# A change to a kernel

A Trainium2 kernel in raw Bass. Each change is traced through the code before it is run; then its result is given, and at the end why.

## The inputs

From the reference program:

~~~python
D_MODEL = 1024
BATCH = 1
SEQ = 512
DEPTH = 2
N_MIXERS = 2
N_LRU = (DEPTH + 1) // 2
N_FOX = DEPTH // 2
D_RNN = D_MODEL
LRU_BLOCKS = 16
LRU_BLOCK_DIM = D_RNN // LRU_BLOCKS
CONV_WIDTH = 4
LRU_C = 8.0
N_HEADS = 16
HEAD_DIM = D_MODEL // N_HEADS
Q_BLOCK = 128
D_FF = 4 * D_MODEL
EPS = 1e-6
NEG_INF = -1e30
N_A = DEPTH // 2
N_B = DEPTH - N_A
HEAD_DIM_2 = 64
N_HEADS_2 = D_MODEL // HEAD_DIM_2
N_META = 16
BLOCK = 128
PAD = BLOCK - N_META
D_DECAY_LORA = max(32, int(round(1.8 * D_MODEL ** 0.5 / 32)) * 32)
D_AAA_LORA = max(32, int(round(1.8 * D_MODEL ** 0.5 / 32)) * 32)
D_MV_LORA = max(32, int(round(1.3 * D_MODEL ** 0.5 / 32)) * 32)
D_GATE_LORA = max(32, int(round(0.6 * D_MODEL ** 0.8 / 32)) * 32)
D_FF_2 = int(math.ceil(8 * D_MODEL / 3 / 256)) * 256
CONV_WIDTH_2 = 3
GN_EPS = 64e-5
RMS_EPS = 1e-6
_drawn_inputs = setup_inputs
def setup_inputs(seed=0):
    out = dict(first_inputs(seed))
    for name, value in second_inputs(seed + 1).items():
        if name != "x":
            out[name + "_2"] = value
    return out
def setup_inputs(seed=0):
    import zlib
    import numpy as np
    out = dict(_drawn_inputs(seed))
    spreads = {}
    factors = {'mix_norm': 3.589,
     'lru_b_r': 4.889,
     'lru_b_i': 3.22,
     'fox_q_gain': 8.0,
     'fox_k_gain': 8.0,
     'norm_mix_g_2': 5.287,
     'norm_ffn_g_2': 5.079,
     'ffn_conv_b_2': 24.083,
     'rw_w1_2': 8.0,
     'rw_w2_2': 8.0,
     'rw_a0_2': 4.724,
     'rw_a1_2': 4.767,
     'rw_a2_2': 4.781,
     'rw_lnx_g_2': 64.0,
     'rw_lnx_b_2': 64.0,
     'kv_norm_g_2': 29.882,
     'final_norm_g_2': 8.089,
     'rw_kk_2': 2.825}
    for name, (base, spread) in spreads.items():
        noise = np.random.default_rng([zlib.crc32(name.encode()), seed]).standard_normal(out[name].shape)
        drawn = base * np.exp(spread * noise) if base else spread * noise
        out[name] = __import__('jax').numpy.asarray(drawn.astype(out[name].dtype))
    for name, factor in factors.items():
        out[name] = (out[name] * factor).astype(out[name].dtype)
    return out
~~~

## The kernel

This version passes the check below. Parts that the changes do not touch are left out, as marked.

~~~python
from contextlib import ExitStack
import concourse.bass as bass
from concourse import mybir
F32 = mybir.dt.float32
ALU = mybir.AluOpType
ACT = mybir.ActivationFunctionType
AX = mybir.AxisListType.X
P = 128
D = 1024
KT = D // P
SEQ = 512
META = 16
TOK = SEQ + META
HEADS = 16
HD = 64
# ... lines 16 to 26 left out
GW = 256
NB = 4
# ... lines 29 to 31 left out
        self.base = {}
    def add(self, name, readers):
        self.base[name] = len(self.readers)
        self.readers += readers
# ... lines 36 to 40 left out
        self.base = {}
    def add(self, name, units):
        self.base[name] = len(self.units)
        self.units += units
# ... lines 45 to 94 left out
def product(pe, k, name, rhs, ready, after=None, width=None):
# ... lines 96 to 99 left out
    for c, w in groups:
        nt = tiles(w)
        for k0 in range(0, nk, kc):
# ... lines 103 to 105 left out
            for j in range(nt):
# ... lines 107 to 110 left out
                for kk in range(nkk):
                    kt = k0 + kk
                    kp = min(P, rows - kt * P)
                    if first and j == 0:
                        ready(kt)
                    for h in range(2):
                        r = rhs(kt, h)
                        mm = pe.matmul(bank[0:m, h, 0:r.shape[1]], slot[0:kp, kk, j * P:j * P + m], r,
                                       start=kt == 0, stop=kt == nk - 1)
                if k0 + nkk == nk:
                    mm.then_inc(k.full, 1)
                elif j == nt - 1:
# ... lines 123 to 135 left out
def filled(eng, k, g):
    eng.wait_ge(k.full, g + 1)
def was_read(eng, k, g):
    if isinstance(g, tuple):
        eng.wait_ge(*g)
        return
    eng.wait_ge(k.read[k.psum.readers[g]], k.psum.read_out(g))
def freed(k, g, ins):
    ins.then_inc(k.read[k.psum.readers[g]], 1)
ONE, TWO, SEVEN, SIX, FOUR, FIVE, THREE = range(7)
class Steps:
    def __init__(self, sem, base):
        self.sem, self.base = sem, base
    def wait(self, eng, n):
        eng.wait_ge(self.sem, self.base + n)
def weight_steps(k, groups):
    k.n_weight_sums += 4 * groups
    return Steps(k.weight_summed, k.n_weight_sums - 4 * groups)
# ... lines 154 to 156 left out
def plan_seven(k, name, src, pairs, row0=0, nk=None, s1_apart=True):
    nk = nk or tiles(src.shape[0])
    norm, k.norm_due = k.norm_due, None
    one = ["act"] + ["dve"] * 6
    k.psum.add(name, one[:2])
    if norm:
        k.psum.add(norm, ["act"])
    k.psum.readers += one[2:] + one * (len(pairs) - 1)
    whole = nk <= KT
    k.sevens[name] = (pairs, nk, whole, norm)
    rows = src[row0 * P:(row0 + nk) * P, :]
    units = []
    for n, (c1, c2) in enumerate(pairs):
        def until(i):
            return ("full", seventh(k, name, n, i) + 1)
        if whole:
            for c, i in ((c1, SIX), (c2, FOUR)):
                units.append(([(0, P, 0, nk, GW, rows[:, c:c + GW].rearrange("(t p) n -> p t n", p=P))], until(i)))
        else:
            for c, odd, i in ((c1, 0, SIX if s1_apart else FIVE), (c1, 1, SIX), (c2, 0, SEVEN), (c2, 1, FOUR)):
                half = rows[:, c:c + GW].rearrange("(t q p) n -> q p t n", q=2, p=P)[odd]
                units.append(([(0, P, 0, nk // 2, GW, half)], until(i)))
    k.weights.add(name, units)
    return norm
def seventh(k, name, n, i):
    return k.psum.base[name] + 7 * n + i + (1 if k.sevens[name][3] and (n or i >= SEVEN) else 0)
# ... lines 183 to 185 left out
    if whole:
        a, b = (k.ring[:, (u + 2 * n + i) % RING] for i in range(2))
        return a[:, 0:nk:2, :], a[:, 1:nk:2, :], b[:, 0:nk:2, :], b[:, 1:nk:2, :]
    return [k.ring[:, (u + 4 * n + i) % RING, 0:nk // 2, :] for i in range(4)]
def block_landed(eng, k, name, n, block):
# ... lines 191 to 197 stand in the diff
        a11, a12, a21, a22 = weight_blocks(k, name, n)
        s1, s2, s4 = S
        stationary = {ONE: a11, TWO: a12, SEVEN: a21, SIX: s2, FOUR: a22, FIVE: a11 if s1 is None else s1, THREE: s4}
# ... lines 201 to 206 stand in the diff
            if i in (ONE, TWO):
                block_landed(pe, k, name, n, i)
            if i == SEVEN:
                summed.wait(pe, 4 * n + 1)
            if i == SIX:
                summed.wait(pe, 4 * n + 4)
            take(pe, k, seventh(k, name, n, i))
        todo = [ONE, TWO, SEVEN, SIX, FOUR, FIVE, THREE]
        if n == 0:
            todo = todo[2:]
            begin(ONE)
            begin(TWO)
            for kk in range(half):
                for i in (ONE, TWO):
                    ready(i, kk)
                    for j in range(2):
                        mm = multiply(i, j, kk)
                    if kk == half - 1:
                        mm.then_inc(k.full, 1)
            if norm:
                sum_squares(pe, k, norm)
        for i in todo:
            begin(i)
            for j in range(2):
                for kk in range(half):
                    if n == 0 and j == 0:
                        ready(i, kk)
                    mm = multiply(i, j, kk)
            mm.then_inc(k.full, 1)
def weight_sums(dve, k, name, n, S, summed, part):
    a11, a12, a21, a22 = weight_blocks(k, name, n)
    s1, s2, s4 = S
    N = 4 * n
    if part in (0, "a21"):
        for b in range(4):
            block_landed(dve, k, name, n, b)
        dve.tensor_tensor(a21, a11, a21, ALU.subtract).then_inc(summed.sem, 1)
    if part in (0, "s2"):
        if n:
            filled(dve, k, seventh(k, name, n - 1, SIX))
        summed.wait(dve, N + 1)
        dve.tensor_tensor(s2, a22, a21, ALU.subtract).then_inc(summed.sem, 1)
    if part == 1:
        if n:
            filled(dve, k, seventh(k, name, n - 1, THREE))
        summed.wait(dve, N + 2)
        dve.tensor_tensor(s4, a12, s2, ALU.subtract).then_inc(summed.sem, 1)
        if s1 is None:
            filled(dve, k, seventh(k, name, n, ONE))
        dve.tensor_tensor(a11 if s1 is None else s1, s2, a11, ALU.add).then_inc(summed.sem, 1)
def in_place(X, T, a, b, hw):
    return T[3][:, a:b, :] if len(T) > 3 else X[:, 2 * a:2 * b:2, hw:2 * hw]
def input_sums(dve, X, T, a, b, hw, parts, done, which=(0, 1, 2, 3)):
    b11, b12 = X[:, 2 * a:2 * b:2, 0:hw], X[:, 2 * a:2 * b:2, hw:2 * hw]
    b21, b22 = X[:, 2 * a + 1:2 * b:2, 0:hw], X[:, 2 * a + 1:2 * b:2, hw:2 * hw]
    t1, t2, t4 = (t[:, a:b, :] for t in T[:3])
    t3 = in_place(X, T, a, b, hw)
    for i in which:
        if i:
            parts.wait(dve, done + min(i, 2))
        o, x, y, op = ((t3, b22, b12, ALU.subtract), (t2, t3, b11, ALU.add), (t4, t2, b21, ALU.subtract),
                       (t1, b22, t2, ALU.subtract))[i]
        dve.tensor_tensor(o, x, y, op).then_inc(parts.sem, 1)
NEEDS = {SEVEN: 1, SIX: 2, FOUR: 3, FIVE: 4}
def keep_first(act, k, name, n, t, hw):
    g = seventh(k, name, n, ONE)
    filled(act, k, g)
    if n:
        was_read(act, k, seventh(k, name, n - 1, THREE))
    freed(k, g, act.copy(t, k.pp[g % NB][:, :, 0:hw]))
def combine(dve, k, name, n, t, u, hw, add, before=None, middle=None, late=None):
    before = before or (lambda e, q, w: None)
    def bank(i):
        g = seventh(k, name, n, i)
        filled(dve, k, g)
        return g, k.pp[g % NB][:, :, 0:hw]
    was_read(dve, k, seventh(k, name, n, ONE))
    before(dve, (0, 0), t)
    g, y = bank(TWO)
    add(dve, (0, 0), t, y, ALU.add, g)
    g, y = bank(SEVEN)
    freed(k, g, dve.tensor_tensor(u, t, y, ALU.add))
    was_read(dve, k, g)
    g, y = bank(SIX)
    link(dve, k, dve.tensor_tensor(u, u, y, ALU.add))
    freed(k, g, dve.tensor_tensor(t, t, y, ALU.add))
    was_read(dve, k, g)
    before(dve, (1, 0), u)
    before(dve, (1, 1), u)
    g, y = bank(FOUR)
    add(dve, (1, 0), u, y, ALU.subtract, g)
    g, y = bank(FIVE)
    add(dve, (1, 1), u, y, ALU.add, None)
    freed(k, g, dve.tensor_tensor(t, t, y, ALU.add))
    was_read(dve, k, g)
    if middle:
        middle(dve)
    if late:
        late(dve)
    before(dve, (0, 1), t)
    g, y = bank(THREE)
    add(dve, (0, 1), t, y, ALU.add, g)
# ... lines 309 to 315 left out
    k.psum, k.weights, k.products, k.n_used = Psum(), Weights(), {}, 0
# ... lines 317 to 319 left out
        def sem(name):
            return ctx.enter_context(nc.semaphore(name))
        k.sem = sem
        k.pp = [ctx.enter_context(nc.psum_tensor(f"pp{i}", [P, 2, 512], F32)) for i in range(NB)]
# ... lines 324 to 331 left out
        k.small = sb("small", [P, 64])
# ... lines 333 to 338 left out
        k.arena = sb("arena", [P, k.NA])
# ... lines 340 to 344 left out
        def work(at, *shape):
            n = 1
            for s in shape:
                n *= s
            assert at + n <= k.NW, (at, n, k.NW)
            v = k.arena[:, k.w0 + at:k.w0 + at + n]
            if len(shape) == 2:
                v = v.rearrange("p (a b) -> p a b", a=shape[0])
            if len(shape) == 3:
                v = v.rearrange("p (a b c) -> p a b c", a=shape[0], b=shape[1])
            return v
        k.work = work
# ... lines 357 to 373 left out
        k.weight_summed = sem("weights_summed")
# ... lines 375 to 411 left out
def link(dve, k, ins):
    k.n_step += 1
    ins.then_inc(k.step, 1)
# ... lines 415 to 482 left out
def load_later_inputs(sp, k):
# ... lines 484 to 489 left out
    sp.dma_start(k.small[0:HEADS, 48:49], k.A["fox_b_f"].rearrange("a n -> n a")).then_inc(k.rest_landed, 16)
# ... lines 491 to 500 left out
def make_constants(pool, k):
# ... lines 502 to 508 left out
    pool.memset(k.small[:, 40:41], EPS).then_inc(k.made, 1)
    pool.memset(k.small[:, 41:42], GN_EPS).then_inc(k.made, 1)
# ... lines 511 to 540 left out
        def keep(at, op, base, pattern, row, fill=0.0):
# ... lines 542 to 603 left out
    n, hw = k.norms[name]
# ... lines 605 to 613 left out
def turn_roots(pe, k, name, spans, tail=False):
# ... lines 615 to 623 left out
def keep_roots(dve, k, name, spans, tail=False):
# ... lines 625 to 639 left out
def root(act, k, name):
    g, hw = k.psum.base[name], k.norms[name][1]
    filled(act, k, g)
    freed(k, g, act.activation(halves(k.rs[:, 0:2 * hw]), k.pp[g % NB][:, :, 0:hw], ACT.Sqrt, bias=k.small[:, 40:41],
                               scale=1.0 / D))
def stage_scale(k, gains, t0, outs=None, square=False, late=False, last=False):
# ... lines 646 to 650 left out
    hw = W // 2
# ... lines 652 to 657 left out
    def scale(e, f):
        was_read(e, k, src[f])
        for gain, o, ready in zip(gains, outs, (k.h_ready, k.kvn_ready)):
            e.tensor_scalar(o[:, f, t0:TOK], k.x[:, f, t0:TOK], pcol(k, gain, f), None, ALU.mult).then_inc(ready, 1)
# ... lines 662 to 695 left out
    hw = (TOK - t0) // 2
    return lambda kt, h: src[:, kt, t0 + h * hw:t0 + (h + 1) * hw]
def h_wait(pe, k, base):
    return lambda kt: pe.wait_ge(k.h_ready, base + kt + 1)
def residual(k, name, t0, scaled=False):
    g = k.psum.base[name]
    hw = (TOK - t0) // 2
# ... lines 703 to 732 left out
def residual_adds(k, name, n, t0, hw, product=None, last=True):
    def quarter(q):
# ... lines 735 to 744 left out
    def add(e, q, w, y, op, g):
        x = quarter(q)
        ins = e.tensor_tensor(x, x, y, op)
        if g is None:
            ins.then_inc(k.x_written, 1)
        else:
            freed(k, g, ins)
        then(e, q)
    def add_scaled(e, q, w, y, op, g):
        x = quarter(q)
        ins = e.tensor_tensor(product, w, y, op)
# ... lines 756 to 761 left out
        ins = e.tensor_tensor(x, x, product, ALU.add)
        if last and q[1]:
            ins.then_inc(k.x_written, 1)
# ... lines 765 to 770 left out
def stage_lru(k):
    t0, hw = META, SEQ // 2
    w_in, w_out = k.A["lru_w_in"][0], k.A["lru_w_out"][0]
# ... lines 774 to 779 left out
    KH = KT // 2
    T_ = [k.ring[:, 0:KH, KT + i, 0:hw] for i in range(3)]
    S_ = [k.work(i * KH * GW, KH, GW) for i in range(3)]
# ... lines 783 to 786 left out
    xb, xc, r, i, T, gate = k.xb, k.xc, k.lr, k.li, k.lT, k.lgate
# ... lines 788 to 794 left out
    def pe(e):
# ... lines 796 to 808 left out
        def ready_out(i, kk):
            if i in (ONE, TWO):
                e.wait_ge(y_s, 2 * kk + i + 1)
            elif i in NEEDS:
                oin_s.wait(e, 4 * kk + NEEDS[i])
        product_seven(e, k, "lru_out", gate, S_, T_, hw, ready_out, osum_s)
    def act(e):
# ... lines 816 to 818 left out
        e.activation(le, la, ACT.Exp, scale=-1.0).then_inc(lam_s, 1)
# ... lines 820 to 832 left out
        for f in range(KT):
            e.activation(T[:, f, :], r[:, f, :], ACT.Tanh, scale=nc8[:, f:f + 1]).then_inc(ta, 1)
            e.wait_ge(ix_s, f + 1)
            e.activation(xc[:, f, :], r[:, f, :], ACT.Exp, scale=c16[:, f:f + 1]).then_inc(ta, 1)
            e.wait_ge(ta, 3 * f + 2)
            e.activation(r[:, f, :], r[:, f, :], ACT.Exp, scale=c8[:, f:f + 1]).then_inc(ta, 1)
        for f in range(KT):
            e.wait_ge(m2_s, f + 1)
            e.activation(T[:, f, :], T[:, f, :], ACT.Sqrt).then_inc(ms_s, 1)
# ... lines 842 to 847 left out
    def dve(e):
# ... lines 849 to 880 left out
        for f in range(KT):
            e.wait_ge(ta, 3 * f + 3)
            e.scalar_tensor_tensor(T[:, f, :], xc[:, f, :], 1.0, T[:, f, :], ALU.add, ALU.mult).then_inc(m2_s, 1)
# ... lines 884 to 893 left out
        for part in range(2):
            weight_sums(e, k, "lru_out", 0, S_, osum_s, part)
        gated(KT - 1)
        for n in range(2):
            before, add = residual_adds(k, "lru_out", n, t0, hw)
            combine(e, k, "lru_out", n, to, uo, hw, add, before,
                    middle=(lambda e: weight_sums(e, k, "lru_out", 1, S_, osum_s, 0)) if n == 0 else None,
                    late=(lambda e: weight_sums(e, k, "lru_out", 1, S_, osum_s, 1)) if n == 0 else None)
# ... lines 902 to 909 left out
def stage_mlp(k, l):
    t0, hw = META, SEQ // 2
# ... lines 912 to 917 left out
    NU, KU, KD = FF // (2 * GW), KT // 2, NF // 4
# ... lines 919 to 926 left out
    X = k.h[:, :, 1 + t0:1 + TOK]
# ... lines 928 to 933 left out
    def pe(e):
        def ready(i, kk):
            if i in (ONE, TWO):
                e.wait_ge(k.h_ready, hb + 2 * kk + i + 1)
            elif i in NEEDS:
                tu_s.wait(e, 4 * kk + NEEDS[i])
        def ready_a(i, kk):
            if i in (ONE, TWO):
                e.wait_ge(squared, kk + 1)
            elif i in NEEDS:
                td_s.wait(e, 4 * kk + NEEDS[i])
        def ready_b(i, kk):
            if i in (ONE, TWO):
                e.wait_ge(squared, NF // 4 + kk + 1)
# ... lines 948 to 950 left out
        product_seven(e, k, downs[0], hid_a, Sd, Td, hw, ready_a, down_s)
        product_seven(e, k, downs[1], hid_b, Sd, Td, hw, ready_b, down_sb)
    def pairs(p):
        return hid[:, 2 * p:2 * p + 2, :]
    def act(e):
        for n in range(NU):
            keep_first(e, k, up, n, t, hw)
# ... lines 958 to 961 left out
            was_read(e, k, seventh(k, up, n, THREE))
            e.activation(pairs(2 * n + 1), pairs(2 * n + 1), ACT.Relu).then_inc(relu, 1)
        for name in downs:
            for n in range(2):
                if n == 0:
                    was_read(e, k, seventh(k, *((up, NU - 1) if name == downs[0] else (downs[0], 1)), THREE))
                keep_first(e, k, name, n, t, hw)
    def dve(e):
        def up_add(n):
            def add(e, q, w, y, op, g):
                f = pair_tile(q, n)
                ins = e.tensor_tensor(hid[:, f:f + 2, q[1] * hw:(q[1] + 1) * hw], w, y, op)
                if g is None:
                    ins.then_inc(made, 1)
                else:
                    freed(k, g, ins)
            return add
        for n in range(NU):
            combine(e, k, up, n, t, u, hw, up_add(n),
                    middle=(lambda e: weight_sums(e, k, up, n + 1, Su, up_s, 0)) if n + 1 < NU else None)
            if n + 1 < NU:
                weight_sums(e, k, up, n + 1, Su, up_s, 1)
            if 0 < n <= NU // 2:
                for p in (2 * n - 2, 2 * n - 1):
                    e.wait_ge(squared, p + 1)
                    input_sums(e, hid_a, Td, p, p + 1, hw, td_s, 4 * p)
        for part in range(2):
            weight_sums(e, k, downs[0], 0, Sd, down_s, part)
        def inputs(which):
            e.wait_ge(squared, NF // 2)
            input_sums(e, hid_b, Td, 0, KD, hw, td_s, 4 * KD, which)
        for name, sums in zip(downs, (down_s, down_sb)):
            for n in range(2):
                before, add = residual_adds(k, name, n, t0, hw, product, last=name == downs[1])
                turn = name == downs[0] and n == 1
                combine(e, k, name, n, t, u, hw, add, before, middle=(lambda e: inputs((0, 1, 2))) if turn else None)
                if n == 0:
                    for part in range(2):
                        weight_sums(e, k, name, 1, Sd, sums, part)
                elif turn:
                    inputs((3,))
                    for part in range(2):
                        weight_sums(e, k, downs[1], 0, Sd, down_sb, part)
# ... lines 1005 to 1010 left out
def plan_tokens(k, name, src, cols, spans, readers):
    n = (len(spans) + 1) // 2
    units, groups = [], list(range(cols[0], cols[1], GW))
    k.psum.add(name, [readers[j % len(readers)] for j in range(n * len(groups))])
    done = k.psum.base[name]
    for c in groups:
        done += n
        units.append(([(0, P, 0, KT, GW, src[:, c:c + GW].rearrange("(t p) n -> p t n", p=P))], ("full", done)))
    k.weights.add(name, units)
    k.products[name] = (groups, spans, n)
def product_tokens(pe, k, name, stationary, ready):
    groups, spans, n = k.products[name]
    g, u = k.psum.base[name], k.weights.base[name]
    for c in groups:
        pe.wait_ge(k.w_landed[u % RING], k.weights.landed(u))
        for j, (a, b) in enumerate(spans):
            if j % 2 == 0:
                take(pe, k, g)
            for kt in range(KT):
                ready(kt)
                mm = pe.matmul(k.pp[g % NB][0:b - a, j % 2, 0:GW], stationary(kt, a, b), k.ring[:, u % RING, kt, 0:GW],
                               start=kt == 0, stop=kt == KT - 1)
            if j % 2 or j == len(spans) - 1:
                mm.then_inc(k.full, 1)
                g += 1
        u += 1
def read_tokens(k, name, eng, me, v, scales):
    groups, spans, n = k.products[name]
    g = k.psum.base[name]
    for c in range(len(groups)):
        for j in range(0, len(spans), 2):
            if k.psum.readers[g] == me:
                filled(eng, k, g)
                for h, (a, b) in enumerate(spans[j:j + 2]):
                    m = b - a
                    o, i, by = v[0:m, j + h, c * GW:(c + 1) * GW], k.pp[g % NB][0:m, h, 0:GW], scales[0:m, j + h:j + h + 1]
                    if me == "act":
                        op = eng.activation(o, i, ACT.Copy, scale=by)
                    else:
                        op = eng.tensor_scalar(o, i, by, None, ALU.mult)
                freed(k, g, op)
            g += 1
def stage_fox(k):
    t0, hw = META, SEQ // 2
    w_in, w_out = k.A["fox_w_in"][0], k.A["fox_w_out"][0]
    hb = k.h_base
    spans = [(META + t * P, META + (t + 1) * P) for t in range(4)]
    NQ = D // GW
    norm = k.norm_due
    plan_product(k, "fox_f", w_in, [(3 * D, 3 * D + HEADS)], "dve")
    for n in range(NQ):
        plan_seven(k, f"fox_qk{n}", w_in, [(2 * n * GW + GW, 2 * n * GW)])
        if n:
# ... lines 1064 to 1072 stand in the diff
    NC = 10 * P
    at = 0
    q = k.work(at, KT, 2, SEQ); at += KT * 2 * SEQ
    kT = k.work(at, KT, 2, SEQ); at += KT * 2 * SEQ
    v = k.work(at, 4, D); at += 4 * D
    o = k.work(at, KT, SEQ); at += KT * SEQ
    raw = k.work(at, 8, SEQ)
    sq = o[:, 4:8, :]
    tq, uq = (k.sq[:, 2, 0:SEQ].rearrange("p (j n) -> p j n", j=2), o[:, 3, :].rearrange("p (j n) -> p j n", j=2))
# ... lines 1082 to 1086 left out
    zero, f_s, c_s, c_put, raw_s, qk_s = (k.sem("fox_" + n) for n in (
        "q_zeroed", "f_logit", "decay_ready", "decay_put", "raw_ready", "qk_ready"))
    s_full, p_s, t_full, o_full, e_s, pt_s, max_s, o_s = (k.sem("att_" + n) for n in (
        "scores", "p_ready", "turned", "o_full", "exp_done", "pt_ready", "max_ready", "o_read"))
# ... lines 1091 to 1094 left out
    put = {0: 0, 1: 512, 3: 896, 2: 1024}
    at_p = {i: c0 for i, bank, b0, c0 in blocks}
    start_early = k.psum.base["fox_out"] % NB < 2
    T = [k.ring[:, 0:KH, KT + i, 0:hw] for i in range(3)]
    So = [k.work(i * KH * GW, KH, GW) for i in range(3)]
# ... lines 1100 to 1117 stand in the diff
        def sums(n):
            for j in range(4):
                t, g = 4 * n + j, k.psum.base[f"fox_sum{n}"] + j
                take(e, k, g)
                e.wait_ge(raw_s, t + 1)
                for h in range(2):
                    mm = e.matmul(k.pp[g % NB][:, h, 0:hw], k.pair[:, :], sq[:, t % 4, h * hw:(h + 1) * hw],
                                  start=True, stop=True)
                mm.then_inc(k.full, 1)
        def ready_qk(i, kk):
# ... lines 1128 to 1140 stand in the diff
        e.wait_ge(c_put, 32)
        def scores(n):
            for j, (i, bank, b0, c0) in enumerate(blocks):
                K_ = (i + 1) * P
                if n:
# ... lines 1146 to 1152 left out
        def turn(n):
            e.wait_ge(p_s, 4 * n + 4)
            for j, (bank, pairs, c0, c1) in enumerate(turns):
                if n:
                    e.wait_ge(pt_s, 3 * (n - 1) + j + 1)
                for d, (kb, i) in enumerate(pairs):
                    mm = e.transpose(k.bank[bank][:, d * P:(d + 1) * P],
                                     pr[:, n % 3, at_p[i] + kb * P:at_p[i] + (kb + 1) * P], k.ident[:, :])
# ... lines 1161 to 1166 stand in the diff
                for p in range(2):
                    h = 2 * f + p
                    mm = e.matmul(k.bank[6 + f % 2][p * HD:(p + 1) * HD, kb * P:SEQ], v[:, kb, h * HD:(h + 1) * HD],
                                  pT[:, h % 3, put[kb]:put[kb] + SEQ - kb * P], start=kb == 0, stop=kb == 3,
                                  skip_group_check=True)
# ... lines 1172 to 1179 left out
        def ready_out(i, kk):
            if i in (ONE, TWO):
                e.wait_ge(o_s, 2 * kk + i + 1 if start_early else KT)
            elif i in NEEDS:
                oin_s.wait(e, NEEDS[i])
        product_seven(e, k, "fox_out", o, So, T, hw, ready_out, osum_s)
    def act(e):
        was_read(e, k, k.psum.base["fox_f"])
        e.activation(az[0:HEADS, :], zf[0:HEADS, :], ACT.Abs, bias=k.small[0:HEADS, 48:49]).then_inc(f_s, 1)
        e.activation(zf[0:HEADS, :], zf[0:HEADS, :], ACT.Identity, bias=k.small[0:HEADS, 48:49]).then_inc(f_s, 1)
        e.wait_ge(f_s, 2)
        e.activation(az[0:HEADS, :], az[0:HEADS, :], ACT.Exp, scale=-1.0).then_inc(f_s, 1)
        e.wait_ge(f_s, 3)
        e.activation(az[0:HEADS, :], az[0:HEADS, :], ACT.Ln, bias=1.0).then_inc(f_s, 1)
        def roots(n):
            for j in range(4):
                t, g = 4 * n + j, k.psum.base[f"fox_sum{n}"] + j
                filled(e, k, g)
                if t >= 2:
                    need(e, t - 2)
                freed(k, g, e.activation(halves(rsq[:, t % 2, 0:SEQ]), k.pp[g % NB][:, :, 0:hw], ACT.Ln,
                                         bias=k.small[:, 40:41], scale=1.0 / HD))
                was_read(e, k, g)
                e.activation(rsq[:, t % 2, 0:SEQ], rsq[:, t % 2, 0:SEQ], ACT.Exp, scale=-0.5).then_inc(root_s, 1)
        def need(e, t):
            e.wait_ge(qk_s, t + 1 if t < KT else KT + 2 * (t - KT + 1))
        for n in range(NQ):
            if n:
                was_read(e, k, seventh(k, f"fox_qk{n - 1}", 0, THREE))
            keep_first(e, k, f"fox_qk{n}", 0, tq, hw)
# ... lines 1210 to 1215 left out
                roots(n - 1)
            for j in range(4):
                t = 4 * n + j
                e.wait_ge(scaled_s, 2 * n + j // 2 + 1)
                if n:
# ... lines 1221 to 1229 stand in the diff
                e.wait_ge(max_s, 3 * n + bank + 1)
                if n >= 3:
                    e.wait_ge(t_full, 3 * (n - 2))
                e.activation(pr[:, n % 3, c0:c0 + K_], k.bank[bank][:, b0:b0 + K_], ACT.Exp,
                             bias=nm[:, 4 * n + j:4 * n + j + 1], accum_out=tot[:, 4 * n + j:4 * n + j + 1]).then_inc(e_s, 1)
# ... lines 1235 to 1240 left out
        e.wait_ge(qk_s, 3 * KT)
# ... lines 1242 to 1247 left out
        for n in range(2):
            keep_first(e, k, "fox_out", n, to, hw)
    def dve(e):
        g = k.psum.base["fox_f"]
        filled(e, k, g)
        freed(k, g, e.tensor_tensor(halves(zf[0:HEADS, :]), k.pp[g % NB][0:HEADS, :, 0:hw], halves(k.rs[0:HEADS, 0:SEQ]), ALU.mult))
        def decay():
# ... lines 1255 to 1260 left out
            link(e, k, e.tensor_scalar(k.small[:, 42:43], pcol(k, "fox_q_gain"), HD ** -0.5, None, ALU.mult))
        def raw_add(n):
            def add(e, quarter, w, y, op, g):
                f = (4 * n + (0 if quarter[0] else 2)) % 8
                out = raw[:, f:f + 2, quarter[1] * hw:(quarter[1] + 1) * hw]
                ins = e.tensor_tensor(out, w, y, op)
                if g is None:
                    link(e, k, ins)
                else:
                    freed(k, g, ins)
                    was_read(e, k, g)
                ins = e.tensor_tensor(out, out, by_token(k, quarter, hw), ALU.mult)
# ... lines 1273 to 1283 stand in the diff
                if t < KT:
                    op0 = e.scalar_tensor_tensor(q[0:HD, t, 0, :], raw[0:HD, t % 8, :], k.small[0:HD, 42:43],
                                                 rsq[0:HD, t % 2, 0:SEQ], ALU.mult, ALU.mult)
                    link(e, k, op0)
                    e.scalar_tensor_tensor(q[HD:P, t, 1, :], raw[HD:P, t % 8, :], k.small[HD:P, 42:43],
                                           rsq[HD:P, t % 2, 0:SEQ], ALU.mult, ALU.mult).then_inc(qk_s, 1)
                else:
                    for p in range(2):
                        rows = slice(p * HD, (p + 1) * HD)
                        e.scalar_tensor_tensor(kT[rows, t - KT, p, :], raw[rows, t % 8, :], pcol(k, "fox_k_gain")[rows, :],
                                               rsq[rows, t % 2, 0:SEQ], ALU.mult, ALU.mult).then_inc(qk_s, 1)
        for n in range(NQ):
            if n >= 2:
                e.wait_ge(qk_s, 4 * (n - 1))
            combine(e, k, f"fox_qk{n}", 0, tq, uq, hw, raw_add(n), middle=next_weights(n, 0), late=next_weights(n, 1))
            if n == 0:
                decay()
# ... lines 1301 to 1310 stand in the diff
                op = e.tensor_reduce(nm[:, 4 * n + j:4 * n + j + 1], k.bank[bank][:, b0:b0 + (i + 1) * P], AX, ALU.max,
                                     negate=True)
                if j != 1:
                    op.then_inc(max_s, 1)
        def scale(n):
# ... lines 1316 to 1324 left out
        for n in range(HEADS + 5):
            if n < HEADS:
                maxima(n)
            if 0 <= n - 1 < HEADS:
                scale(n - 1)
# ... lines 1330 to 1333 left out
        input_sums(e, o, T, 0, KH, hw, oin_s, 0, (0, 1))
        weight_sums(e, k, "fox_out", 0, So, osum_s, "s2")
        weight_sums(e, k, "fox_out", 0, So, osum_s, 1)
        input_sums(e, o, T, 0, KH, hw, oin_s, 0, (2, 3))
        for n in range(2):
            before, add = residual_adds(k, "fox_out", n, t0, hw)
            combine(e, k, "fox_out", n, to, uo, hw, add, before,
                    middle=(lambda e: weight_sums(e, k, "fox_out", 1, So, osum_s, 0)) if n == 0 else None,
                    late=(lambda e: weight_sums(e, k, "fox_out", 1, So, osum_s, 1)) if n == 0 else None)
# ... lines 1343 to 1358 left out
def stage_rwkv_project(k):
    hw = TOK // 2
    A = k.A
    NG = D // GW
# ... lines 1363 to 1370 left out
    plan_product(k, "rw_k1", A["rw_wk_2"][0], [(2 * GW, D)], "act")
# ... lines 1372 to 1402 left out
    rest = k.small[:, 0:KT]
# ... lines 1404 to 1429 left out
    def moving(i):
        return lambda kt, half: mixed(i, kt)[:, half * hw:(half + 1) * hw]
    def pe(e):
        def ready(i):
            return lambda kt: e.wait_ge(mix_s, KT * i + kt + 1)
# ... lines 1435 to 1439 left out
        def first_half():
# ... lines 1441 to 1445 left out
            for kt in range(KT):
                e.wait_ge(mix_s, kt + 1)
# ... lines 1448 to 1466 left out
        for kt in range(KT):
            e.wait_ge(mix_s, 3 * KT + 2 * kt + 2)
# ... lines 1469 to 1494 left out
    def act(e):
# ... lines 1496 to 1505 left out
        e.activation(k.rs[:, :], k.rs[:, :], ACT.Exp, scale=-0.5).then_inc(rooted, 1)
# ... lines 1507 to 1511 left out
        for u in range(NG):
# ... lines 1513 to 1519 left out
            for f in (2 * u, 2 * u + 1):
# ... lines 1521 to 1524 left out
                e.activation(t, t, ACT.Exp, scale=-0.5).then_inc(root_s, 1)
# ... lines 1526 to 1541 left out
        for f in range(KT):
# ... lines 1543 to 1547 left out
            e.activation(spare[j], cums[j], ACT.Exp, scale=-DECAY).then_inc(ex_s, 1)
            e.activation(spare[2 + j], cums[j], ACT.Exp, scale=DECAY).then_inc(ex_s, 1)
            was_read(e, k, up_tile(1, f))
            e.activation(ms[j], a[:, f, :], ACT.Identity, scale=pcol(k, "rw_ka", f), bias=rest[:, f:f + 1]).then_inc(m_s, 1)
# ... lines 1552 to 1658 left out
LEVEL_COUNT = 5
def stage_rwkv_chunks(k):
# ... lines 1661 to 1697 left out
    def cols(i, f, c, before=0, n=CH):
# ... lines 1699 to 1719 left out
    def pe(e):
# ... lines 1721 to 1764 left out
        def merge(c, l):
            for g in range(2):
# ... lines 1767 to 1771 left out
                for j in range(G):
                    f = g * G + j
                    for p in range(2):
                        t = (XTw if l else XT0)[rows(p), f, :]
                        q = Qw[rows(p), f, :]
                        turned = l == LEVEL_COUNT - 1
# ... lines 1778 to 1872 left out
    def dve(e):
# ... lines 1874 to 1894 left out
        def turned(c, l):
# ... lines 1896 to 2072 left out
def stage_rwkv_out(k):
    hw = TOK // 2
# ... lines 2075 to 2091 left out
    KH = KT // 2
    o_s, t_s = weight_steps(k, 2), input_steps(k, 4 * KH)
    T = [k.work(i * KH * hw, KH, hw) for i in range(3)]
# ... lines 2095 to 2097 left out
    S = [k.work(2 * KT * TOK + i * KH * GW, KH, GW) for i in range(3)]
    gate = k.rw_a
    def pe(e):
# ... lines 2101 to 2116 left out
        def ready(i, kk):
            if i in (ONE, TWO):
                e.wait_ge(y_s, 2 * kk + i + 1)
            elif i in NEEDS:
                t_s.wait(e, 4 * kk + NEEDS[i])
        product_seven(e, k, "rw_o", y, S, T, hw, ready, o_s)
    def act(e):
# ... lines 2124 to 2132 left out
        for u in range(NG):
            for f in (2 * u, 2 * u + 1):
# ... lines 2135 to 2138 left out
                freed(k, g, e.activation(halves(rs[:, f % 4, :]), k.pp[g % NB][:, :, 0:hw], ACT.Ln, bias=k.small[:, 41:42],
                                         scale=1.0 / HD))
                was_read(e, k, g)
                e.activation(rs[:, f % 4, :], rs[:, f % 4, :], ACT.Exp, scale=-0.5).then_inc(root_s, 1)
# ... lines 2143 to 2151 left out
    def dve(e):
# ... lines 2153 to 2175 left out
        for n in range(2):
# ... lines 2177 to 2180 left out
            combine(e, k, "rw_o", n, t, u_, hw, add, before,
                    middle=(lambda e: weight_sums(e, k, "rw_o", 1, S, o_s, 0)) if n == 0 else None,
                    late=(lambda e: weight_sums(e, k, "rw_o", 1, S, o_s, 1)) if n == 0 else None)
    plan_pairs(k, "rw_o", False)
    return Stage(pe, act, dve)
def stage_ffn(k, l):
    hw = TOK // 2
    hb = k.h_base
    NF = FF2 // P
    NU = FF2 // GW
# ... lines 2191 to 2208 left out
    X = k.h[:, :, 1:TOK + 1]
# ... lines 2210 to 2220 left out
    def pe(e):
        def ready(i, kk):
            if i in (ONE, TWO):
                e.wait_ge(k.h_ready, hb + 2 * kk + i + 1)
            elif i in NEEDS:
                tu_s.wait(e, 4 * kk + NEEDS[i])
        def ready_down(i, kk):
            if i in (ONE, TWO):
                e.wait_ge(hid_s, 2 * kk + i + 1)
# ... lines 2230 to 2256 left out
    def dve(e):
        e.wait_ge(pad, 1)
        def store(n):
            def add(e, q, w, y, op, g):
                i = slot(n, q[0], 0)
                o = ub[:, i:i + 2, 2 + q[1] * hw:2 + (q[1] + 1) * hw]
                ins = e.tensor_tensor(o, w, y, op)
                if g is None:
                    link(e, k, ins)
                else:
                    freed(k, g, ins)
                    was_read(e, k, g)
                ins = e.tensor_tensor(o, o, by_token(k, q, hw), ALU.mult)
                if q[1]:
                    ins.then_inc(second if q[0] else first, 1)
# ... lines 2272 to 2280 left out
        for n in range(NU):
            combine(e, k, up, n, t, u, hw, store(n),
                    middle=(lambda e: weight_sums(e, k, up, n + 1, Su, up_s, 0)) if n + 1 < NU else None)
# ... lines 2284 to 2330 left out
    for kt in range(KT):
# ... lines 2332 to 2339 left out
def stage_stick(k):
    hw = TOK // 2
    hb = k.h_base
    A = k.A
    spans = [(t * P, min((t + 1) * P, TOK)) for t in range(5)]
# ... lines 2345 to 2353 left out
    KH = KT // 2
# ... lines 2355 to 2361 left out
    at_v = at - KT * TOK - 5 * D
    S = [k.work(at_v + i * KH * GW, KH, GW) for i in range(3)]
    T = [k.work(at - KT * TOK + i * KH * hw, KH, hw) for i in range(4)]
# ... lines 2365 to 2368 left out
    X = k.h[:, :, 1:TOK + 1]
# ... lines 2370 to 2399 left out
    before = list(k.x_before)
# ... lines 2401 to 2407 left out
    def pe(e):
        def ready(base, sem, parts):
            def f(i, kk):
                if i in (ONE, TWO):
                    if sem is not None:
                        e.wait_ge(sem, base + 2 * kk + i + 1)
                else:
                    if i in NEEDS:
                        parts.wait(e, NEEDS[i])
# ... lines 2417 to 2522 left out
    def act(e):
        for f in range(KT):
            for g in x_written:
                was_read(e, k, g)
            e.activation(kvn[:, f, :], k.x[:, f, :], ACT.Copy, scale=pcol(k, "kv_norm", f)).then_inc(k.kvn_ready, 1)
# ... lines 2528 to 2537 left out
        def logs(t, z, i):
            e.activation(t, z, ACT.Abs).then_inc(e_s, 1)
            e.wait_ge(e_s, 2 * i + 1)
            e.activation(t, t, ACT.Exp, scale=-1.0).then_inc(e_s, 1)
# ... lines 2542 to 2575 left out
    def dve(e):
        def q_add(n):
            def add(e, quarter, w, y, op, g):
                f, cols = pair_tile(quarter, n), slice(quarter[1] * hw, (quarter[1] + 1) * hw)
                ins = e.tensor_tensor(product_, w, y, op)
                if g is None:
                    link(e, k, ins)
                else:
                    freed(k, g, ins)
                    was_read(e, k, g)
                link(e, k, e.scalar_tensor_tensor(q[:, f:f + 2, cols], product_, HD ** -0.5, by_token(k, quarter, hw),
                                                  ALU.mult, ALU.mult))
            return add
        def k_add(n):
            def add(e, quarter, w, y, op, g):
                f = pair_tile(quarter, n)
                out = kT[:, f:f + 2, quarter[1] * hw:(quarter[1] + 1) * hw]
                ins = e.tensor_tensor(out, w, y, op)
                if g is None:
                    link(e, k, ins)
                else:
                    freed(k, g, ins)
                    was_read(e, k, g)
                e.tensor_tensor(out, out, by_token(k, quarter, hw), ALU.mult)
# ... lines 2600 to 2603 left out
        combine(e, k, "sb_q", 0, ta, ua, hw, q_add(0), middle=lambda e: weight_sums(e, k, "sb_q", 1, S, q_sums, 0),
                late=lambda e: weight_sums(e, k, "sb_q", 1, S, q_sums, 1))
        combine(e, k, "sb_q", 1, ta, ua, hw, q_add(1), middle=lambda e: k_inputs((0, 1, 2)))
        for part in range(2):
# ... lines 2608 to 2610 left out
        combine(e, k, "sb_k", 0, ta, ua, hw, k_add(0), middle=lambda e: weight_sums(e, k, "sb_k", 1, S, k_sums, 0),
                late=lambda e: weight_sums(e, k, "sb_k", 1, S, k_sums, 1))
# ... lines 2613 to 2663 left out
        for n in range(2):
            before_add, add = residual_adds(k, "sb_out", n, 0, hw)
            combine(e, k, "sb_out", n, ta, ua, hw, add, before_add,
                    middle=(lambda e: weight_sums(e, k, "sb_out", 1, So, o_sums, 0)) if n == 0 else None,
                    late=(lambda e: weight_sums(e, k, "sb_out", 1, So, o_sums, 1)) if n == 0 else None)
# ... lines 2669 to 2830 left out
~~~

## The check

Each version is built for the chip and then run in the instruction-level simulator with its race detector on. The run must end, and the outputs must be finite and agree with the reference within bounds. A version can fail by a data race, a semaphore race, a deadlock, NaN or inf, wrong values, a read of memory that it has not written, or a refusal by the build. The simulator fills memory that was never written with NaN and refuses most reads of bytes that still belong to an earlier tile.

## Change 1, to the kernel above

~~~diff
--- before.py
+++ after.py
@@ -191,7 +191,7 @@
     u = k.weights.base[name]
     u += 2 * n + block // 2 if k.sevens[name][2] else 4 * n + block
     eng.wait_ge(k.w_landed[u % RING], k.weights.landed(u))
-def product_seven(pe, k, name, X, S, T, hw, ready, summed):
+def product_seven(pe, k, name, X, S, T, hw, ready, summed, turned=False):
     pairs, nk, whole, norm = k.sevens[name]
     half = nk // 2
     for n in range(len(pairs)):
@@ -201,6 +201,9 @@
         moving = {ONE: X[:, 0:nk:2, 0:hw], TWO: X[:, 1:nk:2, 0:hw], SEVEN: in_place(X, T, 0, half, hw), SIX: T[1], FOUR: T[2],
                   FIVE: T[0], THREE: X[:, 1:nk:2, hw:2 * hw]}
         def multiply(i, j, kk):
+            if turned:
+                return pe.matmul(k.pp[seventh(k, name, n, i) % NB][:, j, 0:GW], moving[i][:, kk, j * P:(j + 1) * P],
+                                 stationary[i][:, kk, :], start=kk == 0, stop=kk == half - 1)
             return pe.matmul(k.pp[seventh(k, name, n, i) % NB][:, j, 0:hw], stationary[i][:, kk, j * P:(j + 1) * P],
                              moving[i][:, kk, :], start=kk == 0, stop=kk == half - 1)
         def begin(i):
@@ -1064,9 +1067,9 @@
             k.psum.add(f"fox_sum{n - 1}", ["act"] * 4)
     k.psum.add("fox_roots", ["dve"])
     rspans = [(t * P, (t + 1) * P) for t in range(4)]
-    plan_tokens(k, "fox_va", w_in, (2 * D, 2 * D + D // 2), spans, ["act", "dve"])
+    plan_seven(k, "fox_v0", w_in, [(2 * D + GW, 2 * D)])
     k.psum.add(f"fox_sum{NQ - 1}", ["act"] * 4)
-    plan_tokens(k, "fox_vb", w_in, (2 * D + D // 2, 3 * D), spans, ["act", "dve"])
+    plan_seven(k, "fox_v1", w_in, [(2 * D + 3 * GW, 2 * D + 2 * GW)])
     last_tile = len(k.psum.readers)
     plan_seven(k, "fox_out", w_out, [(2 * n * GW + GW, 2 * n * GW) for n in range(2)])
     KH = KT // 2
@@ -1100,18 +1103,25 @@
     to, uo = (k.work(3 * KH * GW + i * 2 * hw, 2, hw) for i in range(2))
     at_v = 2 * KT * 2 * SEQ
     Sq = [k.work(at_v + i * KH * GW, KH, GW) for i in range(3)]
-    Tq = T + [k.work(at_v + 3 * KH * GW, KH, hw)]
+    Sv = [raw[:, 0:2, :].rearrange("p a b -> p (a b)").rearrange("p (t n) -> p t n", t=KH),
+          o[:, 0:2, :].rearrange("p a b -> p (a b)").rearrange("p (t n) -> p t n", t=KH),
+          raw[:, 2:4, :].rearrange("p a b -> p (a b)").rearrange("p (t n) -> p t n", t=KH)]
     X = k.h[:, :, 1 + t0:1 + TOK]
     qsum_s, qin_s = [weight_steps(k, 1) for n in range(NQ)], input_steps(k, 4)
+    vsum_s = [weight_steps(k, 1) for n in range(2)]
+    v_raw, v_s = k.sem("fox_v_added"), k.sem("fox_v_scaled")
+    def v_col(n, quarter):
+        return (2 * n + (0 if quarter[0] else 1)) * GW
     osum_s, oin_s = weight_steps(k, 2), input_steps(k, 4)
     scaled_s, root_s = k.sem("fox_raw_scaled"), k.sem("fox_head_root")
     def first_sums(e):
         weight_sums(e, k, "fox_qk0", 0, Sq, qsum_s[0], "a21")
         e.wait_ge(k.h_ready, hb + KT)
-        input_sums(e, X, Tq, 0, KH, hw, qin_s, 0, (0, 1))
+        filled(e, k, k.psum.base["fox_f"])
+        input_sums(e, X, T, 0, KH, hw, qin_s, 0, (0, 1))
         weight_sums(e, k, "fox_qk0", 0, Sq, qsum_s[0], "s2")
         weight_sums(e, k, "fox_qk0", 0, Sq, qsum_s[0], 1)
-        input_sums(e, X, Tq, 0, KH, hw, qin_s, 0, (2, 3))
+        input_sums(e, X, T, 0, KH, hw, qin_s, 0, (2, 3))
     k.first_sums[norm] = first_sums
     def pe(e):
         product(e, k, "fox_f", h_tile(k, t0), h_wait(e, k, hb))
@@ -1128,13 +1138,13 @@
             if i in NEEDS:
                 qin_s.wait(e, NEEDS[i])
         for n in range(NQ):
-            product_seven(e, k, f"fox_qk{n}", X, Sq, Tq, hw, ready_qk, qsum_s[n])
+            product_seven(e, k, f"fox_qk{n}", X, Sq, T, hw, ready_qk, qsum_s[n])
             if n:
                 sums(n - 1)
         turn_roots(e, k, "fox_roots", rspans)
-        product_tokens(e, k, "fox_va", lambda kt, a, b: k.h[:, kt, 1 + a:1 + b], lambda kt: None)
+        product_seven(e, k, "fox_v0", X, Sv, T, hw, lambda i, kk: None, vsum_s[0], turned=True)
         sums(NQ - 1)
-        product_tokens(e, k, "fox_vb", lambda kt, a, b: k.h[:, kt, 1 + a:1 + b], lambda kt: None)
+        product_seven(e, k, "fox_v1", X, Sv, T, hw, lambda i, kk: None, vsum_s[1], turned=True)
         for g in range(last_tile - NB, last_tile):
             was_read(e, k, g)
         e.wait_ge(qk_s, 3 * KT)
@@ -1161,6 +1171,8 @@
                 mm.then_inc(t_full, 1)
         def values(f):
             e.wait_ge(pt_s, 3 * (2 * f + 2))
+            if f == 0:
+                e.wait_ge(v_s, 16)
             if f >= 2:
                 e.wait_ge(o_s, f - 1)
             for kb in range(4):
@@ -1221,9 +1233,22 @@
                     filled(e, k, k.psum.base[f"fox_sum{n - 1}"] + j)
                 e.activation(sq[:, t % 4, :], raw[:, t % 8, :], ACT.Square).then_inc(raw_s, 1)
         was_read(e, k, k.psum.base["fox_roots"])
-        read_tokens(k, "fox_va", e, "act", v, k.small[:, 50:55])
+        def v_scaled(n):
+            for q, i in (((0, 0), TWO), ((1, 0), FOUR), ((1, 1), None), ((0, 1), THREE)):
+                if i is None:
+                    e.wait_ge(v_raw, n + 1)
+                else:
+                    was_read(e, k, seventh(k, f"fox_v{n}", 0, i))
+                for t in (2 * q[1], 2 * q[1] + 1):
+                    part = v[:, t, v_col(n, q):v_col(n, q) + GW]
+                    e.activation(part, part, ACT.Copy, scale=k.small[:, 50 + t:51 + t]).then_inc(v_s, 1)
+        was_read(e, k, seventh(k, f"fox_qk{NQ - 1}", 0, THREE))
+        keep_first(e, k, "fox_v0", 0, tq, hw)
+        v_scaled(0)
         roots(NQ - 1)
-        read_tokens(k, "fox_vb", e, "act", v[:, :, D // 2:D], k.small[:, 50:55])
+        was_read(e, k, seventh(k, "fox_v0", 0, THREE))
+        keep_first(e, k, "fox_v1", 0, tq, hw)
+        v_scaled(1)
         def exps(n):
             for j, (i, bank, b0, c0) in enumerate(blocks):
                 K_ = (i + 1) * P
@@ -1273,11 +1298,23 @@
                 if quarter[1]:
                     ins.then_inc(scaled_s, 1)
             return add
+        def v_add(n):
+            def add(e, quarter, w, y, op, g):
+                t, c = 2 * quarter[1], v_col(n, quarter)
+                ins = e.tensor_tensor(v[:, t:t + 2, c:c + GW], w, y, op)
+                if g is None:
+                    ins.then_inc(v_raw, 1)
+                else:
+                    freed(k, g, ins)
+            return add
         def next_weights(n, part):
             def f(e):
-                filled(e, k, seventh(k, f"fox_qk{n}", 0, THREE if part else SIX))
-                weight_sums(e, k, f"fox_qk{n + 1}", 0, Sq, qsum_s[n + 1], part)
-            return f if n + 1 < NQ else None
+                if n + 1 < NQ:
+                    filled(e, k, seventh(k, f"fox_qk{n}", 0, THREE if part else SIX))
+                    weight_sums(e, k, f"fox_qk{n + 1}", 0, Sq, qsum_s[n + 1], part)
+                elif part == 0:
+                    weight_sums(e, k, "fox_v0", 0, Sv, vsum_s[0], 0)
+            return f
         def normed(n):
             for t in range(4 * n, 4 * n + 4):
                 e.wait_ge(root_s, t + 1)
@@ -1301,10 +1338,15 @@
             else:
                 normed(n - 1)
         keep_roots(e, k, "fox_roots", rspans)
-        was_read(e, k, k.psum.base["fox_roots"])
-        read_tokens(k, "fox_va", e, "dve", v, k.small[:, 50:55])
+        weight_sums(e, k, "fox_v0", 0, Sv, vsum_s[0], 1)
+        def next_v(part):
+            def f(e):
+                filled(e, k, seventh(k, "fox_v0", 0, THREE if part else SIX))
+                weight_sums(e, k, "fox_v1", 0, Sv, vsum_s[1], part)
+            return f
+        combine(e, k, "fox_v0", 0, tq, uq, hw, v_add(0), middle=next_v(0), late=next_v(1))
         normed(NQ - 1)
-        read_tokens(k, "fox_vb", e, "dve", v[:, :, D // 2:D], k.small[:, 50:55])
+        combine(e, k, "fox_v1", 0, tq, uq, hw, v_add(1))
         def maxima(n):
             for j, (i, bank, b0, c0) in enumerate(blocks):
                 e.wait_ge(s_full, 3 * n + bank + 1)
~~~

### Trace

1. Hunks in order.
- 191/201: `product_seven` gains `turned`, which swaps the operands and writes `pp[g % 4][:, j, 0:GW]`.
- 1064: `fox_va`/`fox_vb` (4 + 4 PSUM entries, 4 weight units) become `fox_v0`/`fox_v1` (7 + 7 entries, 4 units).
- 1100: `Tq` goes and `T` has three entries. New are `Sv` in `raw[0:2]`, `o[0:2]`, `raw[2:4]`, `vsum_s`, `v_raw`, `v_s`, and a wait `filled(fox_f)`.
- 1128: PE runs two turned products.
- 1161: `values(0)` waits for `v_s >= 16`.
- 1221: ACT runs `keep_first` into `tq` and `v_scaled` in place on `v`.
- 1273: `v_add`; `next_weights(3, 0)` forms the first `fox_v0` sums.
- 1301: DVE runs two combines; its `was_read(fox_roots)` goes.

2. Operands. `moving[i][:, kk, j*P:(j+1)*P]` is [128, 128], fp32, in SBUF. `stationary[i][:, kk, :]` must be 256 wide. `tensor_tensor(s2, a22, a21)` pairs ring blocks with a [4, 256] buffer, so the ring width is 256. The output is 128 tokens × 256 columns, and `hw` = `GW` = 256, so `[:, :, 0:hw]` reads all of it. `pp` is [128, 2, 512] fp32, one bank per `j`, so the interleaved ONE/TWO groups each own a bank. Each `Sv` entry is 2 × 512 = 4 × 256 words. All of this is legal.

3. Values. Every product is the transpose of the untransposed form, and `combine` is elementwise. Quarter (0, ·) comes from unit `a`, columns `c1`; quarter (1, ·) comes from `c2`. For `fox_v0`, c1 = 2D+256 and c2 = 2D; `v_col(0, (0,·))` = 256 and `v_col(0, (1,·))` = 0. For `fox_v1` both give 768 and 512. Token half q[1] and bank j give tile 2·q[1]+j, which matches `v[:, t:t+2]` and `small[:, 50+t]`. The eight quarters cover `v` once.

4. In-place `t3`. With three entries `in_place` returns `X[:, 0:8:2, 256:512]`. Does anyone still need the original bytes? `fox_f` reads them, and `filled(e, k, k.psum.base["fox_f"])` precedes the write. ONE and TWO read columns 0:256, THREE reads odd rows, and the token products that read all of `h` are gone. `fox_f` is PE's first work in the stage and waits on `h_ready` and an older bank. The call site of `first_sums` is left out; the printed lines show no cycle.

5. `weight_summed`, from base B. `qsum_s` takes B..B+16, `vsum_s` bases are B+16 and B+20, and `osum_s` is B+24, because `vsum_s` is declared before it. DVE increments 17, 18 in the middle of qk3, 19, 20 after `keep_roots`, 21, 22 in the middle of v0, and 23, 24 in `late`. SEVEN waits for 17 and 21, SIX for 20 and 24. The counts agree.

6. `o[0:2]` (s2). The first write is in combine qk3, and the first read is behind `summed.wait`. `uq` is `o[3]` and `sq` is `o[4:8]`, both disjoint. The second write follows `filled(fox_v0 SIX)`. The definitions of `zf`, `az`, `rsq` and `pr` (1082 to 1086) are left out; no name of this stage whose definition is printed shares these rows.

7. `raw[0:4]` (s1, s4). Tiles t = 8..11 live there (t % 8 = 0..3). ACT's squares are ordered first: `raw_s` 12 releases `sums(2)`, `full` releases `roots(2)`, and `normed(2)` waits for `root_s` 12 before part 1. `normed(2)` reads `raw[3]` on DVE itself, then come `keep_roots` and the write of s4, with no printed wait on `qk_s` 16. Can the write overtake the read? The Trainium skill, "PSUM — Partial Sum Buffer", states that the VectorE queue is strict FIFO. "VectorE: DVE Perf Modes" states that an op starts after the earlier one has consumed its input and emptied the pipe. Its warning concerns read-after-write, and here s4's read of s2 sits behind `summed.wait(dve, N + 2)`. A write after a read, one or more ops later, is therefore in order. The second writes follow `filled(fox_v0 THREE)`, which PE issues after FIVE. Tiles 12..15 use `raw[4:8]` and stay untouched.

8. `v` over `Sq`. `Sq` is `v` tiles 0, 1, 2, last read by qk3 SIX, FIVE and THREE. The first `v` write follows `filled(fox_v0 TWO)`, a later matmul group on the same engine, behind the `full` increments of those groups. No overlap remains.

9. ACT on `v`. (0,0) waits for the read of TWO, (1,0) for FOUR, (0,1) for THREE; each `freed` sits on the instruction that writes that quarter. (1,1) waits for `v_raw` 1, then 2, from a single incrementing line. `v_s` reaches 2 × 4 × 2 = 16, exactly the wait in `values(0)`. The removed DVE `was_read(fox_roots)` guarded DVE's read of `small[:, 50:55]`, which is gone too; ACT keeps its own. `tq` is rewritten after `was_read` of the previous THREE, both times.

10. Cycles. Let r be `fox_roots`; v0 is r+1..r+7, sum3 r+8..r+11, v1 r+12..r+18. The body of `take` is left out; with four tiles, entry g reuses the tile of g−4. ONE (r+1) needs sum2+1, read in `roots(2)`. SIX (r+4) needs `keep_roots` and part 1, both before combine v0. FOUR needs ACT's `keep_first`, which follows squares that need only `scaled_s` 8 and sum2. `sums(3)` needs DVE's reads of SIX..THREE. `roots(3)` follows `v_scaled(0)`; at t = 14 it needs `qk_s` 8 + 2·5 = 18 from `normed(3)`, t = 12, which needs `root_s` 13, already given. v1 ONE needs sum3+0. The ring still carries two units per product, requested one combine ahead as for qk1..qk3. Every wait has its producer earlier in the chain.

11. `start_early`. The base of `fox_out` moves by 14 − 8 = 6, so modulo 4 it moves by 2 and the flag flips. When false, ONE and TWO wait for `o_s` 8. When true, they use `pp` 0 to 2, and banks 6 and 7 stay with `values`. `values(7)` has waited for `pt_s` 48, and `turn(15)` for `p_s` 64. TWO at kk = 3 waits for `o_s` 8 before SEVEN starts. The mapping of `k.bank` is left out; on the printed lines both branches hold.

12. Weighing. No fault is certain. No space is added beyond two semaphores. The possible faults, in order of meeting, are an unseen name in `o[0:2]`, a report on the same-engine rewrite of `raw[0:4]`, and the flipped `start_early` branch. The riskiest new cross-engine access is the in-place write into `h`, closed by `filled(e, k, k.psum.base["fox_f"])`. The version should pass.

Verdict before the run: it passes the check (chance of passing: 70 in 100).

### Result

The version failed with a data race.

~~~text
RaceCondition: Single-core race (core 0)
WRITE(arena) without proper synchronization with prior op READ(arena) which is DVE instruction #488, but this WRITE is only synchronized with DVE instructions through #487.
Prior Instruction I-16947 : DVE TensorScalarPtr wait:S[fox_head_root]>=11 out=[dt.float32@arena_set+25736:[[44232, 64], [1, 512]]] in=[dt.float32@arena_set+41096:[[44232, 64], [1, 512]], dt.float32@par_set+601:[[640, 64], [1, 1]], dt.float32@sq_set:[[1584, 64], [1, 512]]] op0=AluOpType.mult reverse0=False op1=AluOpType.mult reverse1=False apply_transpose=False is_tensor_scalar_addr=False is_scalar_tensor_tensor=True is_tensor_tensor_scan=False negate_second_output=False  update:S[fox_qk_ready]++1
Current Instruction I-16955 : DVE TensorTensor wait:S[weights_summed]>=74 out=[dt.float32@arena_set+41096:[[44232, 128], [1, 1024]]] in=[dt.float32@arena_set+3072:[[44232, 128], [512, 4], [1, 256]], dt.float32@arena_set+35976:[[44232, 128], [1, 1024]]] op=AluOpType.subtract  update:S[weights_summed]++1
~~~

## Trying a fix

The WRITE, I-16955, is `s4` of `fox_v0` into `raw[2:4]` (41096, 1024 words), subtracting `s2` (35976). The READ, I-16947, DVE #488, is `normed(2)` reading the first 64 partitions of `raw[2]` for t = 10 (`fox_head_root` 11). Step 7 named this pair but let queue order stand for completion. Root 12 shows only tile 9 done: before t = 11, `need(e, 9)` waits for `qk_s` 8 + 2·2 = 12, which ends at #487. The message's `weights_summed` wait adds nothing later. Placing `Sv` in `raw[0:4]` set it off. A repair must supply completion of t = 10 and 11, `qk_s` 8 + 2·4 = 16, before part 1. One wait there also guards `s1` in `raw[0:2]`. The second `Sv` round already waits for `fox_v0` products.

~~~diff
--- before.py
+++ after.py
@@ -1339,4 +1339,5 @@
                 normed(n - 1)
         keep_roots(e, k, "fox_roots", rspans)
+        e.wait_ge(qk_s, 2 * KT)
         weight_sums(e, k, "fox_v0", 0, Sv, vsum_s[0], 1)
         def next_v(part):
~~~

`qk_s` reaches exactly 16 with the last read of `normed(2)`, already issued by DVE, so the wait cannot deadlock, and it covers both `s4` and `s1`. Increments 17 to 24 follow it in DVE order, so no count is disturbed, and no space is added. What remains is what the first fault may hide: the in-place scaling of `v`, left-out aliases of `raw` and `o`, and the flipped `start_early` branch. Those orders hold on the printed lines. Chance of passing: 80 in 100.

The patched version passed the check.

The run confirms that this wait closes the reported race and that nothing behind it fails the check; the patched version was not run on a chip. It cures the fault: 16 is exactly the count that tile 11 completes. It keeps the whole change. Directly after the loop, before `keep_roots`, would also do. "Step 7 named this pair" is inexact: step 7 named the read of `raw[3]`. "Increments 17 to 24 follow it" is wrong for two of them: 17 and 18 come from part 0 in the middle of combine qk3, before the wait, and only 19 to 24 follow it. The counts are undisturbed all the same.

## Why change 1 failed

The rule comes from the message: for these two VectorE instructions, the write over bytes that the earlier one reads needs a wait or an explicit drain that shows the read complete. Before the change, DVE wrote nothing into `raw[0:4]` after `normed(2)` on the printed lines, and `raw_add` rewrites `raw` behind `e.wait_ge(qk_s, 4 * (n - 1))`. The Trainium skill's VectorE page measures stale data for read-after-write; harm on a chip from this write-after-read is unclear.

The trace in hindsight. Step 7 noted "no printed wait on `qk_s` 16" and then settled it with "A write after a read, one or more ops later, is therefore in order." It took queue order and the pipe drain as ordering. The VectorE page it cited calls the drain a start-to-start gap rather than a fence, and adds that an op which is not held starts earlier. The step left out that exception and named no line of code that orders the pair.

The printed code showed the convention: the wait before `combine` makes DVE wait on its own reads of `raw` before rewriting it (4 at n = 2, for tiles 0..3; 8 at n = 3, for tiles 0..7).

Step 12 listed this report second among the possible faults and called the write into `h` the riskiest new cross-engine access; the patched version keeps that write. The other two suspicions, `o[0:2]` and `start_early`, also stand unchanged in the patched version, which passed the check.

To carry over. When a change reuses a buffer as scratch on the engine that last read it, look for a semaphore wait that covers those reads before the new write, as this kernel does with `qk_s` for `raw`. Issue order on the Vector queue did not satisfy the race detector.
